# A hybrid transformer block with latent attention, convolution, DFT mixing and FFN

A Trainium2 kernel in Tile, and a series of changes to it. Each change is traced through the code, then its result is given.

The kernel splits float32 operands into a `hi` and a `lo` float32r part and builds most products from three matmuls, as in `mm3`, accumulating in PSUM. Attention runs over four pairs of heads: the generator `prep` builds `qT`, `kT`, `vv` and `qsc` for one pair in steps, while the loop over `i` runs `scores`, `transp` and `weigh` for the pair before it and resumes the generator with `next(nxt, None)`. The feed-forward part streams 512-row by 256-column weight chunks through `load_w` and `form_w`, and multiplies them either quarter by quarter in `plain` or through seven combined forms in `products`. Tiles come from tagged pools with a fixed number of slots. The framework derives the waits between engines from the order in which the code writes and reads each tile, and `manual_schedule` fixes the issue order in some sections.

## The inputs

The reference program's inputs, by name, type and shape:

~~~text
x: float32 [1, 512, 2048]
c: float32 [1, 2048]
ctx: float32 [1, 256, 2048]
c_ctx: float32 [2048]
w_ada: float32 [1, 2048, 12288]
b_ada: float32 [1, 12288]
norm_mix: float32 [1, 2048]
norm_ffn: float32 [1, 2048]
w_in: float32 [1, 2048, 9024]
b_gate: float32 [1, 6144]
q_a_norm: float32 [1, 512]
kv_a_norm: float32 [1, 256]
w_uq: float32 [1, 512, 1536]
w_ukv: float32 [1, 256, 2048]
q_norm: float32 [1, 192]
k_norm: float32 [1, 192]
w_f_out: float32 [1, 512, 2048]
w_mla_out: float32 [1, 1024, 2048]
conv_w: float32 [1, 3, 512]
w_conv_out: float32 [1, 512, 2048]
w_out: float32 [1, 2048, 2048]
w_ffn_gate: float32 [1, 2048, 5632]
w_ffn_up: float32 [1, 2048, 5632]
w_ffn_down: float32 [1, 5632, 2048]
~~~

## The kernel

This version passes the check below. Parts that the changes do not touch are left out, as marked.

~~~python
import math
from contextlib import ExitStack
import concourse.bass as bass
import concourse.tile as tile
from concourse import mybir
from concourse.masks import make_identity
from concourse._compat import with_exitstack
F32 = mybir.dt.float32
F32R = mybir.dt.float32r
BF16 = mybir.dt.bfloat16
AF = mybir.ActivationFunctionType
ALU = mybir.AluOpType
AX = mybir.AxisListType
PS = bass.MemoryType.PSUM
DR = bass.MemoryType.DRAM
P = 128
T = 512
D = 2048
KT = D // P
NCTX = 256
DFF = 5632
H = 8
NOPE = 128
ROPE = 64
KEYS = T + NCTX
OFF_CQ, OFF_CKV, OFF_CX, OFF_CB, OFF_CC, OFF_G = 512, 1024, 1344, 1856, 2368, 2880
EPS = 1e-6
@with_exitstack
def hybrid_block(ctx: ExitStack, tc: tile.TileContext, I, out):
# ... lines 30 to 33 left out
    const = ctx.enter_context(tc.tile_pool(name="const", bufs=1))
    tmp = ctx.enter_context(tc.tile_pool(name="tmp", bufs=3))
    small = ctx.enter_context(tc.tile_pool(name="small", bufs=2))
    ypool = ctx.enter_context(tc.tile_pool(name="ypool", bufs=8))
    dram = ctx.enter_context(tc.tile_pool(name="dram", bufs=1, space=DR))
    padr = ctx.enter_context(tc.tile_pool(name="padr", bufs=1, side="right"))
    for pool, n in ((const, 56), (padr, 56)):
        pad = pool.tile([P, n], F32, name="pad")
        nc.gpsimd.memset(pad, 0.0)
    def t2(name="t2"):
        return tmp.tile([P, 512], F32, tag="t2", name=name)
    def yt(name, dt):
        return ypool.tile([P, 2, 512], dt, tag="yt", name=name)
    def tk(t):
        return slice(t * P, (t + 1) * P)
    def split_load(src, a, n):
        raw = stage.tile([P, a, n], F32, tag="raw", name="raw")
        nc.sync.dma_start(raw, src)
        hi = stage.tile([P, a, n], F32R, tag="whi", name="whi")
        lo = stage.tile([P, a, n], F32R, tag="wlo", name="wlo")
        nc.scalar.copy(hi, raw)
        nc.vector.tensor_tensor(lo, raw, hi.bitcast(F32), op=sub)
        return hi, lo
    def wblk(w, k0, nk, c0, n):
        return split_load(w[k0 * P:(k0 + nk) * P, c0:c0 + n].rearrange("(k p) n -> p k n", p=P), nk, n)
    def mm3(ps, a, b, start, stop):
        nc.tensor.matmul(ps, a[0], b[0], start=start, stop=False)
        nc.tensor.matmul(ps, a[1], b[0], start=False, stop=False)
        nc.tensor.matmul(ps, a[0], b[1], start=False, stop=stop)
    def split_to(hi, lo, src):
        nc.scalar.copy(hi, src)
        nc.vector.tensor_tensor(lo, src, hi.bitcast(F32), op=sub)
    ident = const.tile([P, P], F32, name="ident")
    make_identity(nc, ident)
    ones = const.tile([P, P], F32, name="ones")
    nc.vector.memset(ones, 1.0)
    mhalf = const.tile([P, 8], F32, name="mhalf")
    nc.vector.memset(mhalf, -0.5)
    cols = const.tile([P, P], F32, name="cols")
    cols2 = const.tile([P, P], F32, name="cols2")
    C_C, C_CC, C_NM, C_NF, C_BG, C_QA, C_KVA, C_QN, C_KN = 0, 16, 32, 48, 64, 112, 116, 118, 119
    C2_BA, C2_CW = 0, 96
    def rsq(dst, v):
        nc.gpsimd.tensor_tensor(dst, v, mhalf[:, :v.shape[-1]], op=ALU.pow)
    silc = const.tile([P, 32], F32, name="silc")
    modc = const.tile([P, 4, 16], F32, name="modc")
    a2 = const.tile([P, 16], F32, name="a2")
    AL = const.tile([P, KT, 2], F32, name="AL")
    SH = const.tile([P, KT, 2], F32, name="SH")
    gqk = const.tile([P, 1], F32, name="gqk")
    st_q = const.tile([P, 4], F32, name="st_q")
    rcq = const.tile([P, 4], F32, name="rcq")
    rcq2 = const.tile([P, 4], F32, name="rcq2")
    st_kv = const.tile([P, 6], F32, name="st_kv")
    rkv = const.tile([P, 6], F32, name="rkv")
    rkv2 = const.tile([P, 6], F32, name="rkv2")
    krss = const.tile([P, 6], F32, name="krss")
    krot = const.tile([P, 6, ROPE], F32, name="krot")
    spx = [dram.tile([P, 2, 512], F32, name=f"spx{i}") for i in range(8)]
    spa = [dram.tile([P, 512], F32, name=f"spa{i}") for i in range(KT)]
    spg = [dram.tile([P, 512], F32, name=f"spg{i}") for i in range(KT)]
    spn = [[dram.tile([P, 2, 512], F32, name=f"spn{c}_{i}") for i in range(8)] for c in range(3)]
    spf = [dram.tile([P, 4, 256], F32, name=f"spf{i}") for i in range(DFF // 256)]
    actx = ExitStack()
    actp = actx.enter_context(tc.tile_pool(name="act1", bufs=16, reuse_waits="tile"))
    stage = actx.enter_context(tc.tile_pool(name="stage1", bufs=3, reuse_waits="tile"))
    sx = ExitStack()
    spool = sx.enter_context(tc.tile_pool(name="spool", bufs=6, reuse_waits="tile"))
    rx = ExitStack()
    rawpool = rx.enter_context(tc.tile_pool(name="rawpool", bufs=5, side="right", reuse_waits="tile"))
    psx = ExitStack()
    psp = psx.enter_context(tc.tile_pool(name="ps0", bufs=5, space=PS, reuse_waits="tile"))
    def bank(tag, name, bufs):
        return psp.tile([P, 512], F32, tag=tag, name=name, bufs=bufs)
    def act(name, dt):
        return actp.tile([P, 2, 512], dt, tag="act", name=name)
    order = ExitStack()
    order.enter_context(tc.manual_schedule(engines={mybir.EngineType.SP}))
    xs = small.tile([P, 4, 2], F32, name="xs", bufs=1)
    xT = [yt(f"xT{i}", F32) for i in range(8)]
    def load_tok(src, nt, half, ss, poolf):
        r = []
        for t in range(nt):
            x = poolf()
            nc.sync.dma_start(x, src[t * P:(t + 1) * P, half * 1024:(half + 1) * 1024])
            r.append(x)
        tok_stats(r, half, ss)
        return r
    def tok_stats(r, half, ss):
        for t, x in enumerate(r):
            junk = tmp.tile([P, 1024], BF16, tag="junk", name="junk", bufs=1)
            nc.scalar.activation(junk, x, AF.Square, accum_out=ss[:, t, half:half + 1])
    xr_ = [load_tok(I["x"][0], 4, 0, xs, lambda: spool.tile([P, 1024], F32, tag="s", name="xtok")),
           load_tok(I["x"][0], 4, 1, xs, lambda: actp.tile([P, 1024], F32, tag="act", name="xtok"))]
    rows = t2("rows")
    rows2 = t2("rows2")
    def load_rows(dst, r0, ap, n):
        (nc.scalar if dst is rows else nc.gpsimd).dma_start(dst[r0:r0 + n, :P], ap)
# ... lines 132 to 142 left out
    def x_tr(half):
        r = xr_[half]
        for k in range(8):
            kt = half * 8 + k
            pt = bank("tp", "ptx", 2)
            for t in range(4):
                nc.tensor.transpose(pt[:, t * P:(t + 1) * P], r[t][:, k * P:(k + 1) * P], ident)
            if half == 0 or k % 2 == 0:
                nc.vector.tensor_copy(xT[kt // 2][:, kt % 2], pt)
            else:
                nc.scalar.copy(xT[kt // 2][:, kt % 2], pt)
# ... lines 154 to 162 left out
    cst = [actp.tile([P, 8, P], F32R, tag="act", name=f"cst{i}") for i in range(2)]
# ... lines 164 to 170 left out
    def bcast_rows(dst, rs, n):
        pt = bank("tp", "ptb", 2)
        for t in range(n):
            dg = small.tile([P, P], F32, tag="dg", name="dg", bufs=2)
            nc.vector.tensor_scalar(dg, ident, rs[:, t:t + 1], None, op0=mul)
            nc.tensor.matmul(pt[:, t * P:(t + 1) * P], ones, dg, start=True, stop=True)
        nc.vector.tensor_copy(dst, pt[:, :n * P])
    def row_rstd(ss, n, width):
        ms = small.tile([P, 8], F32, tag="ms", name="ms")
        nc.vector.tensor_tensor(ms[:, :n], ss[:, :, 0], ss[:, :, 1], op=add)
        nc.vector.tensor_scalar(ms[:, :n], ms[:, :n], 1.0 / width, EPS, op0=mul, op1=add)
        rs = small.tile([P, 8], F32, tag="rs", name="rs")
        rsq(rs[:, :n], ms[:, :n])
        return rs
    rbc = spool.tile([P, 512], F32, tag="rbc", name="rbc", bufs=1)
# ... lines 186 to 190 left out
    rbc_c = spool.tile([P, NCTX], F32, tag="rbcc", name="rbc_c", bufs=1)
    POOL_UNITS = (0, 2, 4)
    fps = [bank("ps", f"fps{t}", 5) for t in range(4)]
    fq = []
    def f_step(n=1):
        for _ in range(n):
            if fq:
                c, j, t, fw = fq.pop(0)
                mm3(fps[t], (hh[c][:, j, tk(t)], hl[c][:, j, tk(t)]), fw,
                    c == 0 and j == 0, c == 7 and j == 1)
    for c in range(8):
        gv = bank("gv", "gv", 1) if c % 2 else bank("ps", "gv", 5)
        late = []
        for k2 in range(8):
            if k2 % 2:
                raw = stage.tile([P, 2, 2, 256], F32, tag="raw", name="raws")
            else:
                raw = rawpool.tile([P, 2, 2, 256], F32, tag="raws", name="raws", bufs=4)
# ... lines 209 to 212 left out
            hi = stage.tile([P, 2, 512], F32R, tag="whi", name="whi")
            lo = stage.tile([P, 2, 512], F32R, tag="wlo", name="wlo")
# ... lines 215 to 233 left out
        gs = small.tile([P, 4, 2, 2], F32, tag="gs", name="gs")
        nc.vector.tensor_copy(gs.rearrange("p a b c -> p (a b c)"), pt[:, :16])
        g2 = small.tile([P, 4, 2], F32, tag="g2", name="g2")
# ... lines 237 to 252 left out
        rawf = stage.tile([P, 2, 512], F32, tag="raw", name="rawf")
        nc.sync.dma_start(rawf, w_in[2 * c * P:2 * (c + 1) * P, 0:512].rearrange("(k p) n -> p k n", p=P))
        for j in range(2):
            fhi = rawpool.tile([P, 512], F32R, tag="fhi", name="fhi", bufs=3)
            flo = rawpool.tile([P, 512], F32R, tag="flo", name="flo", bufs=3)
# ... lines 258 to 260 left out
    Fh = [spool.tile([P, 2, 512], F32R, tag="s", name=f"Fh{i}") for i in range(2)]
    Fl = [spool.tile([P, 2, 512], F32R, tag="s", name=f"Fl{i}") for i in range(2)]
    for t in range(4):
        split_to(Fh[t // 2][:, t % 2], Fl[t // 2][:, t % 2], fps[t])
    def hk(kt, sl=slice(None)):
        return hh[kt // 2][:, kt % 2, sl], hl[kt // 2][:, kt % 2, sl]
    mod_steps = []
    mod_acc = [None]
    def mod_step(b, kt):
        raw = rpool_m.tile([P, 1024], F32, tag="mraw", name="mraw")
        nc.sync.dma_start(raw, w_ada[kt * P:(kt + 1) * P, 2 * D + b * 1024:2 * D + (b + 1) * 1024])
        if kt == 0:
            mod_acc[0] = apool.tile([P, 1024], F32, tag="macc", name="macc", bufs=1)
# ... lines 274 to 276 left out
        if kt == KT - 1:
            acc = mod_acc[0]
            pt = bank("tp", "ptm", 2)
            hi = stage.tile([P, 2, 512], F32R, tag="whi", name="mhi")
            lo = stage.tile([P, 2, 512], F32R, tag="wlo", name="mlo")
# ... lines 282 to 297 left out
    def mods(n=1):
        for _ in range(n):
            if mod_steps:
                mod_step(*mod_steps.pop(0))
    rx.close()
    cqx = ExitStack()
    cqp = cqx.enter_context(tc.tile_pool(name="cqp", bufs=4, side="right", reuse_waits="tile"))
    cqr = [spool.tile([P, 2, 512], F32, tag="s", name=f"cqr{i}") for i in range(2)]
    ctok = [[None, None], [None, None]]
    cqps = [bank("ps", f"cqp{t}", 5) for t in range(4)]
    for k2 in range(8):
        w = wblk(w_in, 2 * k2, 2, OFF_CQ, 512)
        nc.sync.dma_start(spx[k2], xT[k2])
        if 2 <= k2 < 6:
            i, t = (k2 - 2) // 2, k2 % 2
            ctok[i][t] = ypool.tile([P, 1024], F32, tag="yt", name="ctok")
# ... lines 314 to 318 left out
    for t in range(4):
        junk = tmp.tile([P, 1024], BF16, tag="junk", name="junk", bufs=1)
# ... lines 321 to 325 left out
    cqT = [[cqp.tile([P, 512], F32R, tag="cq3", name=f"cqT{j}{s}", bufs=8) for s in range(2)] for j in range(4)]
# ... lines 327 to 334 left out
    cs = small.tile([P, 2, 2], F32, name="cs", bufs=1)
# ... lines 336 to 338 left out
    for q in range(4):
        hch[q] = ypool.tile([P, 4, NCTX], F32R, tag="yt", name=f"hch{q}")
        hcl[q] = ypool.tile([P, 4, NCTX], F32R, tag="yt", name=f"hcl{q}")
# ... lines 342 to 364 left out
    kvr = [spool.tile([P, 3, 320], F32, tag="s", name=f"kvr{i}") for i in range(2)]
    for t in range(6):
        junk = tmp.tile([P, 1024], BF16, tag="junk", name="junk", bufs=1)
# ... lines 368 to 372 left out
    psp = psx.enter_context(tc.tile_pool(name="ps1", bufs=6, space=PS, reuse_waits="tile"))
    gx = ExitStack()
    gpool = gx.enter_context(tc.tile_pool(name="gpool", bufs=8, side="right", reuse_waits="tile"))
# ... lines 376 to 379 left out
    def rope_tables(pool, gain, name):
        cs = t2("rcs")[:, :256].rearrange("p (t s f) -> p t s f", t=4, s=2)
        nc.sync.dma_start(cs, I["rope"].rearrange("(t p) (s f) -> p t s f", p=P, s=2))
        gb = const.tile([P, ROPE], F32, name="gb" + name)
        nc.sync.dma_start(gb, gain[0, NOPE:].partition_broadcast(P))
        C = pool.tile([P, 4, ROPE], F32, tag="C" + name, name="C" + name, bufs=1)
        S = pool.tile([P, 4, ROPE], F32, tag="S" + name, name="S" + name, bufs=1)
        g1 = gb[:, 0:32].unsqueeze(1).broadcast_to([P, 4, 32])
        g2 = gb[:, 32:64].unsqueeze(1).broadcast_to([P, 4, 32])
        nc.vector.tensor_tensor(C[:, :, :32], cs[:, :, 0], g1, op=mul)
        nc.vector.tensor_tensor(C[:, :, 32:], cs[:, :, 0], g2, op=mul)
        nc.vector.scalar_tensor_tensor(S[:, :, :32], cs[:, :, 1], -1.0, g2, op0=mul, op1=mul)
        nc.vector.tensor_tensor(S[:, :, 32:], cs[:, :, 1], g1, op=mul)
        return C, S, gb
    Ck, Sk, gk = rope_tables(gpool, I["k_norm"], "k")
    for t in range(6):
        kr = kvr[t // 3][:, t % 3, 256:320]
        if t < 4:
            a = small.tile([P, 2, ROPE], F32, tag="ra", name="ra")
            b = small.tile([P, 2, ROPE], F32, tag="rb", name="rb")
# ... lines 400 to 405 left out
    ckvT = [[cqp.tile([P, KEYS], F32R, tag="cq2", name=f"ckvT{j}{s}", bufs=4) for s in range(2)] for j in range(2)]
# ... lines 407 to 416 left out
    TH = T // 2 + 2
    G = [ypool.tile([P, 2, 2, 272], F32R, tag="yt", name=f"G{g}")[:, :, :, :TH] for g in range(4)]
# ... lines 419 to 446 left out
    rpool_m = rmx.enter_context(tc.tile_pool(name="mraw", bufs=3, reuse_waits="tile"))
    kv0p = cqx.enter_context(tc.tile_pool(name="kv0p", bufs=2, side="right", reuse_waits="tile"))
    ax = ExitStack()
    apool = ax.enter_context(tc.tile_pool(name="apool", bufs=2, side="right", reuse_waits="tile"))
    sel = apool.tile([P, 2, P], F32R, tag="sel", bufs=1, name="sel")
    nc.gpsimd.memset(sel.bitcast(F32), 0.0)
    for i in range(2):
        nc.scalar.copy(sel[:, i, i:i + 1], ones[:, :1])
    def proj_pair(w, c0, nkt, rhs, name, side=0):
        pp = [bank("ps", name, 6) for _ in range(2)]
        for k0 in range(0, nkt, 4):
            ww = wblk(w, k0, 4, c0, 256)
            mods(side)
            for k in range(4):
                kt = k0 + k
                for n in range(2):
                    mm3(pp[n], (ww[0][:, k, tk(n)], ww[1][:, k, tk(n)]), rhs(kt), kt == 0, kt == nkt - 1)
        return pp
    vTh = [yt(f"vTh{i}", F32R) for i in range(2)]
    vTl = [yt(f"vTl{i}", F32R) for i in range(2)]
    for i in range(2):
# ... lines 468 to 470 left out
        for n in range(2):
            ct = 2 * i + n
            wv = [cols2[:, C2_CW + 4 * k + ct:C2_CW + 4 * k + ct + 1] for k in range(3)]
            uu = apool.tile([P, 512], F32, tag="cu", name="cu", bufs=2)
            yy = apool.tile([P, 512], F32, tag="cy", name="cy", bufs=2)
# ... lines 476 to 485 left out
    def fk(kt):
        return fTh[kt // 2][:, kt % 2], fTl[kt // 2][:, kt % 2]
    def vk(kt):
        return vTh[kt // 2][:, kt % 2], vTl[kt // 2][:, kt % 2]
    def gate(b, j, n, pp):
        s = apool.tile([P, 512], F32, tag="sg", name="sg", bufs=4)
        nc.scalar.activation(s, pp, AF.Sigmoid, bias=cols[:, C_BG + b * 16 + 2 * j + n:C_BG + b * 16 + 2 * j + n + 1])
        return s
    for j in range(8):
# ... lines 495 to 503 left out
        for n in range(2):
            nc.vector.tensor_tensor(s2[n], s2[n], yc[n], op=mul)
            nc.gpsimd.tensor_tensor(s0[n], s0[n], s2[n], op=add)
            nc.sync.dma_start(spa[2 * j + n], s0[n])
        g1 = proj_pair(w_in, OFF_G + D + c0, KT, hk, "pg1", 1)
        for n in range(2):
            s1 = gate(1, j, n, g1[n])
            nc.sync.dma_start(spg[2 * j + n], s1)
    mods(200)
    raw = stage.tile([P, 2, 512], F32, tag="raw", name="raw")
    nc.sync.dma_start(raw, w_ukv[:, :512].rearrange("(k p) n -> p k n", p=P))
    kv0 = [kv0p.tile([P, 2, 512], F32R, tag="kv0", name=f"kv0{s}", bufs=2) for s in range(2)]
    split_to(kv0[0], kv0[1], raw)
    ax.close()
    rmx.close()
    actx.close()
    psx.close()
    bx = ExitStack()
    bpool = bx.enter_context(tc.tile_pool(name="bpool", bufs=4, reuse_waits="tile"))
    stage = bx.enter_context(tc.tile_pool(name="stageb", bufs=2, reuse_waits="tile"))
    rpool = bx.enter_context(tc.tile_pool(name="rpool", bufs=2, side="right", reuse_waits="tile"))
    psx = ExitStack()
    psp = psx.enter_context(tc.tile_pool(name="ps2", bufs=2, space=PS, reuse_waits="tile"))
    Cq, Sq, _ = rope_tables(rpool, I["q_norm"], "q")
    heads, attn = {}, []
    def prep(hp):
        W = {}
        def raw_load(w, k0, c0, n):
            raw = stage.tile([P, 2, n], F32, tag="raw", name="raw")
            nc.sync.dma_start(raw, w[k0 * P:(k0 + 2) * P, c0:c0 + n].rearrange("(k p) n -> p k n", p=P))
            return raw
        def split_raw(raw, n):
            hi = stage.tile([P, 2, n], F32R, tag="whi", name="whi")
            lo = stage.tile([P, 2, n], F32R, tag="wlo", name="wlo")
            split_to(hi, lo, raw)
            return hi, lo
        R = {} if hp == 0 else {"kv": raw_load(w_ukv, 0, hp * 512, 512)}
        R[0] = raw_load(w_uq, 0, hp * 384, 384)
        yield
        kT = [bpool.tile([P, 4, KEYS], F32R, tag="kT", name=f"kT{s}") for s in range(2)]
        vv = [[bpool.tile([P, 3, 2, P], F32R, tag="vh", name=f"vh{u}"),
               kv0p.tile([P, 3, 2, P], F32R, tag="kv0", name=f"vl{u}", bufs=2) if hp == H // 2 - 1
               else ypool.tile([P, 3, 2, P], F32R, tag="yt", name=f"vl{u}")] for u in range(2)]
        qT = [bpool.tile([P, 4 - 2 * s, 512], F32R, tag=f"qT{s}", name=f"qT{s}", bufs=2) for s in range(2)]
        sq = small.tile([P, 4, 2], F32, tag="sq", name="sq")
        qsc = small.tile([P, 4, 2], F32, tag="qsc", name="qsc")
        heads[hp] = (qT, kT, vv, qsc)
        def kv_mm(t):
            kvw = W["kv"]
            if hp == 0 and t % 2:
                ps = psp.tile([P, 2, 512], F32, tag="sc", name="kvps", bufs=2)[:, 0]
            else:
                ps = bank("mm", "kvps", 2)
            for kt in range(2):
                mm3(ps, (ckvT[kt][0][:, tk(t)], ckvT[kt][1][:, tk(t)]), (kvw[0][:, kt], kvw[1][:, kt]), kt == 0, kt == 1)
            p3 = ps.rearrange("p (h s d) -> p h s d", h=2, s=2)
            ss = small.tile([P, 2], F32, tag="kss", name="kss")
            junk = tmp.tile([P, 1024], BF16, tag="junk", name="junk", bufs=1)
            for h in range(2):
                nc.scalar.activation(junk[:, :P], p3[:, h, 0], AF.Square, accum_out=ss[:, h:h + 1])
            nc.gpsimd.tensor_scalar(ss, ss, rkv2[:, t:t + 1], krss[:, t:t + 1], op0=mul, op1=add)
            rk = small.tile([P, 2], F32, tag="rk", name="rk")
            rsq(rk, ss)
            vh, vl = vv[t // 3][0][:, t % 3], vv[t // 3][1][:, t % 3]
            nc.scalar.activation(vh, p3[:, :, 1], AF.Copy, scale=rkv[:, t:t + 1])
            nc.vector.scalar_tensor_tensor(vl, p3[:, :, 1], rkv[:, t:t + 1], vh.bitcast(F32), op0=mul, op1=sub)
            kn = small.tile([P, 2], F32, tag="kn", name="kn")
            nc.gpsimd.tensor_scalar(kn, rk, rkv[:, t:t + 1], None, op0=mul)
            return t, p3, rk, kn
        def kv_scale(t, p3, rk, kn):
            ks = t2("ks")
            for h in range(2):
                nc.scalar.activation(ks[:, tk(h)], p3[:, h, 0], AF.Copy, scale=kn[:, h:h + 1])
                nc.gpsimd.tensor_scalar(ks[:, 256 + P * h:256 + P * h + P].rearrange("p (u d) -> p u d", u=2),
                                        krot[:, t].unsqueeze(1).broadcast_to([P, 2, ROPE]), rk[:, h:h + 1], None, op0=mul)
            return ks
        def kv_tr(t, ks):
            pt = bank("tp", "ptk", 2)
            for i in range(4):
                nc.tensor.transpose(pt[:, tk(i)], ks[:, tk(i)], ident)
            pn = pt[:, :256].rearrange("p (a b) -> p a b", a=2)
            kh, kl = kT[0][:, :2, tk(t)], kT[1][:, :2, tk(t)]
            nc.scalar.activation(kh, pn, AF.Copy, scale=gqk)
            nc.vector.scalar_tensor_tensor(kl, pn, gqk, kh.bitcast(F32), op0=mul, op1=sub)
            split_to(kT[0][:, 2:, tk(t)], kT[1][:, 2:, tk(t)], pt[:, 256:].rearrange("p (a b) -> p a b", a=2))
        def q_mm(t):
            if hp == 0 and t % 2:
                ps = psp.tile([P, 2, 512], F32, tag="sc", name="qps", bufs=2)[:, 0]
            else:
                ps = bank("mm", "qps", 2)
            for kt in range(4):
                w = W["q"][kt // 2]
                mm3(ps[:, :384], (cqT[kt][0][:, tk(t)], cqT[kt][1][:, tk(t)]), (w[0][:, kt % 2], w[1][:, kt % 2]), kt == 0, kt == 3)
            p3 = ps[:, :384].rearrange("p (h d) -> p h d", h=2)
            junk = tmp.tile([P, 1024], BF16, tag="junk", name="junk", bufs=1)
            for h in range(2):
                nc.scalar.activation(junk[:, :192], p3[:, h], AF.Square, accum_out=sq[:, t, h:h + 1])
            qs = t2("qs")
            nc.scalar.copy(qs[:, :256].rearrange("p (h d) -> p h d", h=2), p3[:, :, :NOPE])
            ra = small.tile([P, 2, ROPE], F32, tag="ra", name="ra")
            rb = small.tile([P, 2, ROPE], F32, tag="rb", name="rb")
            x1, x2 = p3[:, :, 128:160], p3[:, :, 160:192]
            nc.vector.tensor_tensor(ra, p3[:, :, 128:192], Cq[:, t].unsqueeze(1).broadcast_to([P, 2, ROPE]), op=mul)
            nc.vector.tensor_tensor(rb[:, :, :32], x2, Sq[:, t, :32].unsqueeze(1).broadcast_to([P, 2, 32]), op=mul)
            nc.vector.tensor_tensor(rb[:, :, 32:], x1, Sq[:, t, 32:].unsqueeze(1).broadcast_to([P, 2, 32]), op=mul)
            nc.vector.tensor_tensor(qs[:, 256:].rearrange("p (h u d) -> p h u d", h=2, u=2),
                                    ra.unsqueeze(2).broadcast_to([P, 2, 2, ROPE]),
                                    rb.unsqueeze(2).broadcast_to([P, 2, 2, ROPE]), op=add)
            return qs
        def q_tr(t, qs):
            pt = bank("tp", "ptq", 2)
            for i in range(4):
                nc.tensor.transpose(pt[:, tk(i)], qs[:, tk(i)], ident)
            p4 = pt.rearrange("p (a b) -> p a b", a=4)
            nc.scalar.copy(qT[0][:, :, tk(t)], p4)
            nc.vector.tensor_tensor(qT[1][:, :, tk(t)], p4[:, :2], qT[0][:, :2, tk(t)].bitcast(F32), op=sub)
            nc.vector.tensor_tensor(qT[0][64:, 2:, tk(t)], p4[64:, 2:], qT[0][64:, 2:, tk(t)].bitcast(F32), op=sub)
            if t == 3:
                for u in range(4):
                    nc.vector.tensor_scalar(sq[:, u], sq[:, u], rcq2[:, u:u + 1], EPS, op0=mul, op1=add)
                rsq(qsc.rearrange("p a b -> p (a b)"), sq.rearrange("p a b -> p (a b)"))
                for u in range(4):
                    nc.vector.tensor_scalar(qsc[:, u], qsc[:, u], rcq[:, u:u + 1], 192.0 ** -0.5, op0=mul, op1=mul)
        W["kv"] = kv0 if hp == 0 else split_raw(R["kv"], 512)
        yield
        prev = None
        for t in range(6):
            if prev is not None:
                ks = kv_scale(*prev)
            yield
            new = kv_mm(t)
            if prev is not None:
                kv_tr(t - 1, ks)
            prev = new
            if t == 4:
                W["q"] = [split_raw(R[0], 384)]
            if t == 5:
                R[1] = raw_load(w_uq, 2, hp * 384, 384)
            yield
        for t in range(4):
            if t == 0:
                ks = kv_scale(*prev)
                W["q"].append(split_raw(R[1], 384))
            yield
            new = q_mm(t)
            if t == 0:
                kv_tr(5, ks)
            else:
                q_tr(t - 1, prev)
            prev = new
            yield
        q_tr(3, prev)
    def scores(i):
        hp, h, qt = i // 8, i // 4 % 2, i % 4
        qT, kT, vv, qsc = heads[hp]
        sc = psp.tile([P, 2, 512], F32, tag="sc", name="sc", bufs=2)
        for half in range(2):
            ksl = slice(384 * half, 384 * half + 384)
            o = sc[:, half, :384]
            mm3(o, (qT[0][:, h, tk(qt)], qT[1][:, h, tk(qt)]), (kT[0][:, h, ksl], kT[1][:, h, ksl]), True, False)
            for s in range(2):
                nc.tensor.matmul(o, qT[0][:, 2 + h, tk(qt)], kT[s][:, 2 + h, ksl], start=False, stop=s == 1)
        s3 = sc[:, :, :384]
        mx = small.tile([P, 1], F32, tag="mx", name="mx")
        nc.vector.reduce_max(mx, s3, axis=AX.XY)
        nb = small.tile([P, 1], F32, tag="nb", name="nb")
        nc.vector.tensor_scalar(nb, mx, qsc[:, qt, h:h + 1], -1.0, op0=mul, op1=mul)
        pr = rpool.tile([P, 2, 384], F32, tag="pr", name="pr")
        sm = small.tile([P, 1], F32, tag="sm", name="sm")
        nc.scalar.activation(pr, s3, AF.Exp, bias=nb, scale=qsc[:, qt, h:h + 1], accum_out=sm)
        return pr, sm
    def divide(pr, sm):
        ri = small.tile([P, 1], F32, tag="ri", name="ri")
        nc.vector.reciprocal(ri, sm)
        nc.vector.tensor_scalar(pr, pr, ri, None, op0=mul)
        return pr
    def transp(i, pr, PT):
        for half in range(2):
            pt = bank("tp", "ptp", 2)
            for b in range(3):
                nc.tensor.transpose(pt[:, tk(b)], pr[:, half, tk(b)], ident)
            p3t = pt[:, :384].rearrange("p (a b) -> p a b", a=3)
            split_to(PT[half][0][:, :, tk(i % 2)], PT[half][1][:, :, tk(i % 2)], p3t)
    def weigh(i, PT):
        hp, h, qp = i // 8, i // 4 % 2, i % 4 // 2
        vv = heads[hp][2]
        if hp == len(attn):
            attn.append((yt(f"ath{hp}", F32R), yt(f"atl{hp}", F32R)))
        av = bank("mm", "avps", 2)
        for kt in range(6):
            v = vv[kt // 3]
            mm3(av[:, :256], (v[0][:, kt % 3, h], v[1][:, kt % 3, h]), (PT[kt // 3][0][:, kt % 3], PT[kt // 3][1][:, kt % 3]),
                kt == 0, kt == 5)
        o = slice(256 * qp, 256 * qp + 256)
        split_to(attn[hp][0][:, h, o], attn[hp][1][:, h, o], av[:, :256])
    for _ in prep(0):
        pass
    NI = 4 * H
    nxt = prep(1)
    next(nxt)
    PTs = {}
    order = ExitStack()
    order.enter_context(tc.manual_schedule())
    prs = {0: divide(*scores(0))}
    for i in range(NI):
        if i % 2 == 0:
            PTs[i // 2] = [[rpool.tile([P, 3, 256], F32R, tag=f"PT{s}", name=f"PT{s}", bufs=3) for s in range(2)]
                           for _ in range(2)]
        ahead = scores(i + 1) if i + 1 < NI else None
        if i % 2 == 0 and i > 0:
            weigh(i - 1, PTs.pop(i // 2 - 1))
        next(nxt, None)
        transp(i, prs.pop(i), PTs[i // 2])
        for _ in range(3 if i % 8 in (1, 3, 5, 6) else 1):
            next(nxt, None)
        if i % 8 == 7 and i // 8 + 2 < H // 2:
            nxt = prep(i // 8 + 2)
            next(nxt)
        if ahead:
            prs[i + 1] = divide(*ahead)
    weigh(NI - 1, PTs.pop(NI // 2 - 1))
    order.close()
    psx.close()
    bx.close()
    cqx.close()
    act2x = ExitStack()
    actp = act2x.enter_context(tc.tile_pool(name="act2", bufs=16, reuse_waits="tile"))
    stage = act2x.enter_context(tc.tile_pool(name="stage2", bufs=3, reuse_waits="tile"))
    ex = ExitStack()
    ep = ex.enter_context(tc.tile_pool(name="ep1", bufs=2, side="right", reuse_waits="tile"))
    psx = ExitStack()
    psp = psx.enter_context(tc.tile_pool(name="ps3", bufs=6, space=PS, reuse_waits="tile"))
    def ak(kt):
        return attn[kt // 2][0][:, kt % 2], attn[kt // 2][1][:, kt % 2]
    mh, ml = [], []
    for j in range(8):
        mh.append(act(f"mh{j}", F32R))
        ml.append(act(f"ml{j}", F32R))
        ld = []
        for n in range(2):
            g = ep.tile([P, 512], F32, tag="lg", name="lg", bufs=4)
            a = ep.tile([P, 512], F32, tag="la", name="la", bufs=4)
            nc.sync.dma_start(g, spg[2 * j + n])
            nc.sync.dma_start(a, spa[2 * j + n])
            ld.append((g, a))
        ym = proj_pair(I["w_mla_out"][0], 256 * j, 8, ak, "pym")
        for n in range(2):
# ... lines 751 to 754 left out
    def mk(kt):
        return mh[kt // 2][:, kt % 2], ml[kt // 2][:, kt % 2]
    ex.close()
    MS = (0, 3, 2, 5, 4, 6, 1)
    FO = (0, 2, 6, 4, 3, 1, 5)
    wg, wu, wd = I["w_ffn_gate"][0], I["w_ffn_up"][0], I["w_ffn_down"][0]
    NP = DFF // 256
    CH = ((0, 8), (8, 8), (16, 6))
    wx = ExitStack()
    wpool = wx.enter_context(tc.tile_pool(name="wforms", bufs=3, side="right", reuse_waits="tile"))
    raws, forms = {}, {}
    seq = [[("u" if w else "g", j, "h", (wg, wu)[w], 0, 8) for w in (0, 1)] for j in range(NP)]
    seq = [seq[0]] + [[b] for p in seq[1:] for b in p]
    for q, (p0, n_p) in enumerate(CH):
        seq += [[(q, j, q, wd, 2 * p0, n_p)] for j in range(8)]
    G = []
    for bs in seq:
        G += [(b, c) for c in range(bs[0][5] // 2) for b in bs]
    PL = 12
    def is_plain(i):
        return i < PL or G[i][0][0] not in ("g", "u")
    def load_w(i):
        if i < len(G):
            (_, j, _, w, r0, _), c = G[i]
            r0 = (r0 + 4 * c) * P
            raws[i] = wpool.tile([P, 2, 4, P], F32, tag="raw", name="raw", bufs=2)
            nc.sync.dma_start(raws[i].rearrange("p u (b q) n -> p (u b) (q n)", b=2),
                              w[r0:r0 + 4 * P, 256 * j:256 * j + 256].rearrange("(k p) n -> p k n", p=P))
    def form_w(i):
        if i < len(G):
            r = raws.pop(i)
            hi = wpool.tile([P, 2, 7, P], F32R, tag="fhi", name="whi")
            lo = wpool.tile([P, 2, 7, P], F32R, tag="flo", name="wlo")
            forms[i] = (hi, lo)
            if is_plain(i):
                split_to(hi[:, :, 0:4], lo[:, :, 0:4], r)
                return
            f = wpool.tile([P, 2, 4, P], F32, tag="wsum", name="wsum", bufs=2)
            nc.gpsimd.tensor_tensor(f[:, :, 0:2], r[:, :, 1:3], r[:, :, 3:4].broadcast_to([P, 2, 2, P]), op=add)
            nc.gpsimd.tensor_tensor(f[:, :, 2], f[:, :, 0], r[:, :, 2], op=add)
            nc.gpsimd.tensor_tensor(f[:, :, 3], f[:, :, 2], r[:, :, 0], op=add)
            split_to(hi[:, :, 0:3], lo[:, :, 0:3], r[:, :, 0:3])
            split_to(hi[:, :, 3:7], lo[:, :, 3:7], f)
    ex = ExitStack()
    ep = ex.enter_context(tc.tile_pool(name="ep2", bufs=2, side="right", reuse_waits="tile"))
    xa = [None] * 8
    sqa = ep.tile([P, 512], F32, tag="sqa", name="sqa", bufs=1)
    nc.vector.scalar_tensor_tensor(a2, modc[:, 2], 1.0, cols[:, C_NF:C_NF + 16], op0=add, op1=mul)
    pms = bank("tp", "pms", 2)
    def mk(kt):
        return mh[kt // 2][:, kt % 2], ml[kt // 2][:, kt % 2]
    def sumsq(s, start, stop):
        for t in range(4):
            nc.tensor.matmul(pms[:, t:t + 1], s[:, tk(t)], ones[:, :1], start=start and t == 0, stop=stop and t == 3)
    order = ExitStack()
    for j in range(8):
        xr = ep.tile([P, 2, 512], F32, tag="xr", name="xr", bufs=1)
        nc.sync.dma_start(xr, spx[j])
        if j == 7:
            sumsq(sqa, True, False)
        po = proj_pair(I["w_out"][0], 256 * j, KT, mk, "pwo")
        xn = ep.tile([P, 2, 512], F32, tag="xn", name="xn", bufs=1)
        xa[j] = yt(f"xa{j}", F32)
        if j == 7:
            order.enter_context(tc.manual_schedule())
            load_w(3)
            load_w(4)
        for n in range(2):
            kt = 2 * j + n
            nc.vector.scalar_tensor_tensor(xn[:, n], po[n], modc[:, 0, kt:kt + 1], xr[:, n], op0=mul, op1=add)
            if kt == 0:
                nc.scalar.activation(sqa, xn[:, n], AF.Square)
            else:
                s = t2("sq2")
                nc.scalar.activation(s, xn[:, n], AF.Square)
                if j < 7:
                    nc.gpsimd.tensor_tensor(sqa, sqa, s, op=add)
                else:
                    sumsq(s, False, n == 1)
        for n in range(2):
            nc.scalar.activation(xa[j][:, n], xn[:, n], AF.Copy, scale=a2[:, 2 * j + n:2 * j + n + 1])
        nc.sync.dma_start(spn[0][j], xn)
        if j in (3, 4, 5):
            load_w(j - 3)
            form_w(j - 3)
    ms = small.tile([P, 8], F32, tag="ms", name="ms")
    nc.vector.tensor_scalar(ms[:, :4], pms[:, :4], 1.0 / D, EPS, op0=mul, op1=add)
    rs = small.tile([P, 8], F32, tag="rs", name="rs")
    rsq(rs[:, :4], ms[:, :4])
    rb2 = bank("tp", "ptb", 2)
    for t in range(4):
        dg = ep.tile([P, P], F32, tag="dg2", name="dg2", bufs=4)
        nc.vector.tensor_scalar(dg, ident, rs[:, t:t + 1], None, op0=mul)
        nc.tensor.matmul(rb2[:, tk(t)], ones, dg, start=True, stop=True)
    rbs = tmp.tile([P, 512], F32, tag="junk", name="rbs", bufs=1)
    def norm(c, rb):
        h = xa[c]
        if c == 0:
            for j in range(2):
                nc.vector.tensor_tensor(h[:, j], h[:, j], rb, op=mul)
        else:
            nc.vector.tensor_tensor(h, h, rb.unsqueeze(1).broadcast_to([P, 2, 512]), op=mul)
        for j in range(2):
            nc.scalar.activation(h[:, j], h[:, j], AF.Identity, bias=modc[:, 1, 2 * c + j:2 * c + j + 1])
    norm(0, rb2)
    nc.scalar.copy(rbs, rb2)
    ex.close()
    psx.close()
    act2x.close()
    mx_ = ExitStack()
    mpool = mx_.enter_context(tc.tile_pool(name="mpool", bufs=8, reuse_waits="tile"))
    psx = ExitStack()
    psp = psx.enter_context(tc.tile_pool(name="ps4", bufs=2, space=PS, reuse_waits="tile"))
    mv, arr = {}, {}
    def load_a(q, p):
        arr[q, p] = yt("araw", F32).rearrange("p a (b n) -> p (a b) n", b=2)
        nc.sync.dma_start(arr[q, p], spf[CH[q][0] + p])
    def form_a(q, p):
        m = mv[q, p] = mpool.tile([P, 2, 7, 256], F32R, tag="mv", name=f"mv{p}")
        split_to(m[:, 0, 0:4], m[:, 1, 0:4], arr.pop((q, p)))
    def form_h(p):
        b = xa[p].rearrange("p k (h t) -> p (k h) t", h=2)
        m = mv["h", p] = mpool.tile([P, 2, 7, 256], F32R, tag="mv", name=f"mv{p}")
        if p == 0:
            for j in range(2):
                split_to(m[:, 0, 2 * j:2 * j + 2], m[:, 1, 2 * j:2 * j + 2], b[:, 2 * j:2 * j + 2])
        else:
            split_to(m[:, 0, 0:4], m[:, 1, 0:4], b)
        if p < 6:
            norm(p + 2, rbs)
    def form_hs(p):
        b = xa[p].rearrange("p k (h t) -> p (k h) t", h=2)
        m = mv["h", p]
        ta = t2("ta").rearrange("p (a n) -> p a n", a=2)
        tb = t2("tb")[:, :256]
        nc.gpsimd.tensor_tensor(ta, b[:, 3:4].broadcast_to([P, 2, 256]), b[:, 1:3], op=sub)
        nc.vector.tensor_tensor(tb, b[:, 1], ta[:, 1], op=sub)
        nc.vector.tensor_tensor(b[:, 0], b[:, 0], tb, op=sub)
        split_to(m[:, 0, 4:6], m[:, 1, 4:6], ta)
        split_to(m[:, 0, 6], m[:, 1, 6], tb)
    def form_h0(p):
        b = xa[p].rearrange("p k (h t) -> p (k h) t", h=2)
        split_to(mv["h", p][:, 0, 3], mv["h", p][:, 1, 3], b[:, 0])
    def plain(sp, hi, lo, q, c, n_p):
        for u in range(2):
            m = mv[q, 2 * c + u]
            for k in range(2):
                for n in range(2):
                    w = 2 * k + n
                    mm3(sp[:, 2 * n:2 * n + 2].rearrange("p a n -> p (a n)"), (hi[:, u, w], lo[:, u, w]),
                        [m[:, x, 2 * k:2 * k + 2].rearrange("p a n -> p (a n)") for x in range(2)],
                        c + u + k == 0, 2 * c + u + 1 == n_p and k == 1)
    def products(sp, hi, lo, q, c, n_p):
        for u in range(2):
            m = mv[q, 2 * c + u]
            first, last = c + u == 0, 2 * c + u == n_p - 1
            for f in FO:
                o = sp[:, f]
                nc.tensor.matmul(o, hi[:, u, f], m[:, 0, MS[f]], start=first and f % 2 == 0, stop=False, skip_group_check=True)
                nc.tensor.matmul(o, lo[:, u, f], m[:, 0, MS[f]], start=False, stop=False, skip_group_check=True)
                nc.tensor.matmul(o, hi[:, u, f], m[:, 1, MS[f]], start=False, stop=last, skip_group_check=True)
    def recombine(sp, out):
        wk = yt("wk", F32).rearrange("p a (b n) -> p (a b) n", b=2)
        nc.scalar.copy(wk[:, 0], sp[:, 2])
        nc.vector.tensor_tensor(wk[:, 1], sp[:, 5], wk[:, 0], op=sub)
        nc.vector.tensor_tensor(wk[:, 2:4], sp[:, 3:5], wk[:, 1:2].broadcast_to([P, 2, 256]), op=add)
        nc.vector.tensor_tensor(out[:, 0], sp[:, 0], wk[:, 0], op=add)
        nc.vector.tensor_tensor(out[:, 1], sp[:, 6], wk[:, 2], op=sub)
        nc.vector.tensor_tensor(out[:, 2], sp[:, 1], wk[:, 3], op=add)
        nc.vector.tensor_tensor(out[:, 3], sp[:, 4], wk[:, 2], op=add)
    halves = {}
    def load_x(kind, j):
        xds[j] = yt("xd", F32)
        nc.sync.dma_start(xds[j], spn[kind][j])
    def close_block(kind, j, sp, last):
        pl = sp[:, 0:4]
        if kind in ("g", "u"):
            if kind == "u" and j == 0:
                o = pl
            elif kind == "g" and j == 0:
                o = wpool.tile([P, 2, 4, P], F32, tag="wsum", name="fo", bufs=2).rearrange("p u q n -> p (u q n)") \
# ... lines 936 to 975 left out
    def at(i, *w):
        beside.setdefault(i, []).append(w)
# ... lines 978 to 992 left out
    for i, (b, c) in enumerate(G):
# ... lines 994 to 1001 left out
        if c == 0:
            sps[b[:2]] = psp.tile([P, 8, 256], F32, tag="sp", name="pf" + {"g": "g", "u": "u"}.get(b[0], "d"))
# ... lines 1004 to 1019 left out
_INS = ["x", "c", "ctx", "c_ctx", "w_ada", "b_ada", "norm_mix", "norm_ffn", "w_in", "b_gate", "q_a_norm", "kv_a_norm",
        "w_uq", "w_ukv", "q_norm", "k_norm", "w_f_out", "w_mla_out", "conv_w", "w_conv_out", "w_out",
        "w_ffn_gate", "w_ffn_up", "w_ffn_down"]
def _tables():
    import numpy as np
    t = np.arange(T)
    inv = (np.float32(10000.0) ** (-np.arange(16, dtype=np.float32) / np.float32(16))).astype(np.float32)
    ang = np.concatenate([(t // 64)[:, None].astype(np.float32) * inv, (t % 64)[:, None].astype(np.float32) * inv], axis=1)
    rope = np.concatenate([np.cos(ang), np.sin(ang)], axis=1).astype(np.float32)
    a = 2 * np.pi * ((t[:, None] * np.arange(T // 2 + 2)[None]) % T) / T
    dft_t = np.stack([np.cos(a), np.sin(a)]).astype(np.float32)
    n = np.arange(P)
    b = 2 * np.pi * ((n[:, None] * n[None]) % P) / P
    dft_c = (np.stack([np.cos(b), np.sin(b)]) / math.sqrt(T * P)).astype(np.float32)
    return {"rope": rope, "dft_t": dft_t, "dft_c": dft_c}
def kernel(**inputs):
# ... lines 1036 to 1044 left out
    for name, v in given.items():
        a = _np.ascontiguousarray(v)
        arrays[f"in_{name}_dram"] = a
        aps[name] = nc.dram_tensor(f"in_{name}_dram", a.shape, _mybir.dt.from_np(a.dtype), kind="ExternalInput").ap()
    o = nc.dram_tensor("out_0_dram", (T, D), _mybir.dt.from_np(_np.dtype("float32")), kind="ExternalOutput").ap()
# ... lines 1050 to 1054 left out
~~~

## The check

Each version is built for the chip and then run in the instruction-level simulator with its race detector on. The run must end, and the outputs must be finite and agree with the reference within bounds. A version can fail by a data race (a PSUM bank conflict among them), a semaphore race, a deadlock, NaN or inf, wrong values, a read of memory that it has not written, or a refusal by the build. The simulator fills memory that was never written with NaN and refuses most reads of bytes that still belong to an earlier tile. Tile gives a tile its slot at its first write; tiles of one tag take their slots in the order in which the code first writes them, while other ready work may be reordered; a deadlock over slots is found when the kernel is built.

## Change 1, to the kernel above

~~~diff
--- before.py
+++ after.py
@@ -527,19 +527,6 @@
     Cq, Sq, _ = rope_tables(rpool, I["q_norm"], "q")
     heads, attn = {}, []
     def prep(hp):
-        W = {}
-        def raw_load(w, k0, c0, n):
-            raw = stage.tile([P, 2, n], F32, tag="raw", name="raw")
-            nc.sync.dma_start(raw, w[k0 * P:(k0 + 2) * P, c0:c0 + n].rearrange("(k p) n -> p k n", p=P))
-            return raw
-        def split_raw(raw, n):
-            hi = stage.tile([P, 2, n], F32R, tag="whi", name="whi")
-            lo = stage.tile([P, 2, n], F32R, tag="wlo", name="wlo")
-            split_to(hi, lo, raw)
-            return hi, lo
-        R = {} if hp == 0 else {"kv": raw_load(w_ukv, 0, hp * 512, 512)}
-        R[0] = raw_load(w_uq, 0, hp * 384, 384)
-        yield
         kT = [bpool.tile([P, 4, KEYS], F32R, tag="kT", name=f"kT{s}") for s in range(2)]
         vv = [[bpool.tile([P, 3, 2, P], F32R, tag="vh", name=f"vh{u}"),
                kv0p.tile([P, 3, 2, P], F32R, tag="kv0", name=f"vl{u}", bufs=2) if hp == H // 2 - 1
@@ -548,7 +535,10 @@
         sq = small.tile([P, 4, 2], F32, tag="sq", name="sq")
         qsc = small.tile([P, 4, 2], F32, tag="qsc", name="qsc")
         heads[hp] = (qT, kT, vv, qsc)
+        W = {}
         def kv_mm(t):
+            if t == 0:
+                W["kv"] = kv0 if hp == 0 else wblk(w_ukv, 0, 2, hp * 512, 512)
             kvw = W["kv"]
             if hp == 0 and t % 2:
                 ps = psp.tile([P, 2, 512], F32, tag="sc", name="kvps", bufs=2)[:, 0]
@@ -569,8 +559,6 @@
             nc.vector.scalar_tensor_tensor(vl, p3[:, :, 1], rkv[:, t:t + 1], vh.bitcast(F32), op0=mul, op1=sub)
             kn = small.tile([P, 2], F32, tag="kn", name="kn")
             nc.gpsimd.tensor_scalar(kn, rk, rkv[:, t:t + 1], None, op0=mul)
-            return t, p3, rk, kn
-        def kv_scale(t, p3, rk, kn):
             ks = t2("ks")
             for h in range(2):
                 nc.scalar.activation(ks[:, tk(h)], p3[:, h, 0], AF.Copy, scale=kn[:, h:h + 1])
@@ -587,6 +575,8 @@
             nc.vector.scalar_tensor_tensor(kl, pn, gqk, kh.bitcast(F32), op0=mul, op1=sub)
             split_to(kT[0][:, 2:, tk(t)], kT[1][:, 2:, tk(t)], pt[:, 256:].rearrange("p (a b) -> p a b", a=2))
         def q_mm(t):
+            if t == 0:
+                W["q"] = [wblk(w_uq, 2 * i, 2, hp * 384, 384) for i in range(2)]
             if hp == 0 and t % 2:
                 ps = psp.tile([P, 2, 512], F32, tag="sc", name="qps", bufs=2)[:, 0]
             else:
@@ -624,35 +614,16 @@
                 rsq(qsc.rearrange("p a b -> p (a b)"), sq.rearrange("p a b -> p (a b)"))
                 for u in range(4):
                     nc.vector.tensor_scalar(qsc[:, u], qsc[:, u], rcq[:, u:u + 1], 192.0 ** -0.5, op0=mul, op1=mul)
-        W["kv"] = kv0 if hp == 0 else split_raw(R["kv"], 512)
+        prev = None
+        for mmf, trf, n in ((kv_mm, kv_tr, 6), (q_mm, q_tr, 4)):
+            for t in range(n):
+                r = mmf(t)
+                if prev is not None:
+                    prev[0](*prev[1:])
+                prev = (trf, t, r)
+                yield
+        prev[0](*prev[1:])
         yield
-        prev = None
-        for t in range(6):
-            if prev is not None:
-                ks = kv_scale(*prev)
-            yield
-            new = kv_mm(t)
-            if prev is not None:
-                kv_tr(t - 1, ks)
-            prev = new
-            if t == 4:
-                W["q"] = [split_raw(R[0], 384)]
-            if t == 5:
-                R[1] = raw_load(w_uq, 2, hp * 384, 384)
-            yield
-        for t in range(4):
-            if t == 0:
-                ks = kv_scale(*prev)
-                W["q"].append(split_raw(R[1], 384))
-            yield
-            new = q_mm(t)
-            if t == 0:
-                kv_tr(5, ks)
-            else:
-                q_tr(t - 1, prev)
-            prev = new
-            yield
-        q_tr(3, prev)
     def scores(i):
         hp, h, qt = i // 8, i // 4 % 2, i % 4
         qT, kT, vv, qsc = heads[hp]
@@ -671,8 +642,6 @@
         pr = rpool.tile([P, 2, 384], F32, tag="pr", name="pr")
         sm = small.tile([P, 1], F32, tag="sm", name="sm")
         nc.scalar.activation(pr, s3, AF.Exp, bias=nb, scale=qsc[:, qt, h:h + 1], accum_out=sm)
-        return pr, sm
-    def divide(pr, sm):
         ri = small.tile([P, 1], F32, tag="ri", name="ri")
         nc.vector.reciprocal(ri, sm)
         nc.vector.tensor_scalar(pr, pr, ri, None, op0=mul)
@@ -699,30 +668,24 @@
     for _ in prep(0):
         pass
     NI = 4 * H
-    nxt = prep(1)
-    next(nxt)
+    nxt = iter(())
     PTs = {}
-    order = ExitStack()
-    order.enter_context(tc.manual_schedule())
-    prs = {0: divide(*scores(0))}
+    prs = {0: scores(0)}
     for i in range(NI):
+        if i % 8 == 0 and i // 8 + 1 < H // 2:
+            nxt = prep(i // 8 + 1)
         if i % 2 == 0:
             PTs[i // 2] = [[rpool.tile([P, 3, 256], F32R, tag=f"PT{s}", name=f"PT{s}", bufs=3) for s in range(2)]
                            for _ in range(2)]
-        ahead = scores(i + 1) if i + 1 < NI else None
+        if i + 1 < NI:
+            prs[i + 1] = scores(i + 1)
         if i % 2 == 0 and i > 0:
             weigh(i - 1, PTs.pop(i // 2 - 1))
+        transp(i, prs.pop(i), PTs[i // 2])
         next(nxt, None)
-        transp(i, prs.pop(i), PTs[i // 2])
-        for _ in range(3 if i % 8 in (1, 3, 5, 6) else 1):
+        if i % 8 in (1,3,5,6):
             next(nxt, None)
-        if i % 8 == 7 and i // 8 + 2 < H // 2:
-            nxt = prep(i // 8 + 2)
-            next(nxt)
-        if ahead:
-            prs[i + 1] = divide(*ahead)
     weigh(NI - 1, PTs.pop(NI // 2 - 1))
-    order.close()
     psx.close()
     bx.close()
     cqx.close()
~~~

The change drops the early weight loads, the split kv_scale and divide steps and the manual schedule from the attention loop, loading weights inside kv_mm and q_mm and re-pacing prep. Two things are to be checked: whether prep issues q_tr(3) for a head pair before scores first reads that pair's qT and qsc, and whether the two stage slots of raw, whi and wlo suffice for wblk's loads.

Each of the first ten resumptions of `prep` runs one `mmf(t)` and, after the first, the transpose of the step before it. Six kv steps and four q steps end in ten yields, so `q_tr(3)` is the closing `prev[0](*prev[1:])` of the eleventh resumption. The generator is bound at `i % 8 == 0` and resumed 1, 2, 1, 2, 1, 2, 2 times for `i % 8` from 0 to 6, which is eleven. `scores(i + 1)` first enters the next pair at the top of `i % 8 == 7`. The writes of `qT` and `qsc` therefore precede their first read in the code, and the reads wait for them.

`split_load` uses the rebound `stage`, two slots per tag. The kv load takes one `whi` and one `wlo`, last read by `kv_mm(5)`. The two loads in `q_mm(0)` take the free slot and then that one, whose readers stand earlier. The next pair's kv load waits only for matmuls up to `q_mm(3)`. Each `raw` is finished after its copy and subtraction. Every slot wait points back to earlier work, so no circle forms.

Verdict: it passes the check.

Result: the version passed the check.

## Change 2, on top of change 1

~~~diff
--- before.py
+++ after.py
@@ -810,17 +810,13 @@
         nc.vector.tensor_scalar(dg, ident, rs[:, t:t + 1], None, op0=mul)
         nc.tensor.matmul(rb2[:, tk(t)], ones, dg, start=True, stop=True)
     rbs = tmp.tile([P, 512], F32, tag="junk", name="rbs", bufs=1)
+    nc.scalar.copy(rbs, rb2)
     def norm(c, rb):
         h = xa[c]
-        if c == 0:
-            for j in range(2):
-                nc.vector.tensor_tensor(h[:, j], h[:, j], rb, op=mul)
-        else:
-            nc.vector.tensor_tensor(h, h, rb.unsqueeze(1).broadcast_to([P, 2, 512]), op=mul)
+        nc.vector.tensor_tensor(h, h, rb.unsqueeze(1).broadcast_to([P, 2, 512]), op=mul)
         for j in range(2):
             nc.scalar.activation(h[:, j], h[:, j], AF.Identity, bias=modc[:, 1, 2 * c + j:2 * c + j + 1])
     norm(0, rb2)
-    nc.scalar.copy(rbs, rb2)
     ex.close()
     psx.close()
     act2x.close()
~~~

The change copies rb2 into rbs before norm(0, rb2) rather than after it, and lets norm multiply both halves of xa[0] in one broadcast instruction. Two things are to be checked: whether the broadcast view of rb2 in PSUM gives both halves of h the same 512 columns, and whether rbs, in the junk slot, holds the finished rb2 before norm(c, rbs) reads it.

`rb2` is one PSUM bank of 512 float32 columns, filled by four finished matmuls on disjoint `tk(t)` columns. `rb.unsqueeze(1).broadcast_to([P, 2, 512])` adds a free dimension of two that steps by zero, and dim 0 stays the partitions, so `h[:, 0]` and `h[:, 1]` meet the same 512 columns. The Trainium skill's PSUM page allows a VectorE instruction one tensor input from PSUM; here `h` is in SBUF and only `rb` is in PSUM. The two `Identity` activations read `h` after this write.

`rbs` takes the single `junk` slot, 2 KiB per partition, the size of a `[P, 1024]` BF16 tile. The earlier `junk` tiles in `prep` are only written, by `Square` activations traced long before. `nc.scalar.copy(rbs, rb2)` reads what the four matmuls wrote and so waits for them, and each `norm(p + 2, rbs)` in `form_h` waits for the copy.

The copy and the multiply both only read `rb2`, so their order changes no value. The framework keeps ScalarE and VectorE apart on the bank, and `psx.close()` stands after both.

Verdict: it passes the check.

Result: the version passed the check.

## Change 3, on top of change 1

~~~diff
--- before.py
+++ after.py
@@ -527,6 +527,19 @@
     Cq, Sq, _ = rope_tables(rpool, I["q_norm"], "q")
     heads, attn = {}, []
     def prep(hp):
+        W = {}
+        def raw_load(w, k0, c0, n):
+            raw = stage.tile([P, 2, n], F32, tag="raw", name="raw")
+            nc.sync.dma_start(raw, w[k0 * P:(k0 + 2) * P, c0:c0 + n].rearrange("(k p) n -> p k n", p=P))
+            return raw
+        def split_raw(raw, n):
+            hi = stage.tile([P, 2, n], F32R, tag="whi", name="whi")
+            lo = stage.tile([P, 2, n], F32R, tag="wlo", name="wlo")
+            split_to(hi, lo, raw)
+            return hi, lo
+        R = {} if hp == 0 else {"kv": raw_load(w_ukv, 0, hp * 512, 512)}
+        R[0] = raw_load(w_uq, 0, hp * 384, 384)
+        yield
         kT = [bpool.tile([P, 4, KEYS], F32R, tag="kT", name=f"kT{s}") for s in range(2)]
         vv = [[bpool.tile([P, 3, 2, P], F32R, tag="vh", name=f"vh{u}"),
                kv0p.tile([P, 3, 2, P], F32R, tag="kv0", name=f"vl{u}", bufs=2) if hp == H // 2 - 1
~~~

The change puts raw_load, split_raw, early weight loads into R and a first yield back at the head of prep, leaving the rest of prep as it was. Two things are to be checked: whether the raw tiles held in R give up their two stage slots to wblk's loads, and whether prep still issues q_tr(3) before scores reads the next pair's qsc.

For pairs 1 to 3 `R` receives two `raw` tiles, which is both slots of that tag in `stage`. Each is written by its `nc.sync.dma_start` and touched by nothing else: `split_raw` is never called and `R` is not read again. A tile's release depends on its accessors, not on the Python reference, so each slot is free once its DMA has landed. As far as the tiles in `R` go, the `raw` tiles that `wblk` asks for later wait only for those DMAs, and no circle forms.

The head of `prep` now ends in a yield of its own. The first resumption stops there, the next ten run `kv_mm(0)` to `q_mm(3)`, and `q_tr(3)` belongs to the twelfth. The loop resumes the generator 1, 2, 1, 2, 1, 2, 2 times for `i % 8` from 0 to 6, eleven in all.

At `i == 7`, `prs[i + 1] = scores(i + 1)` comes before `next(nxt, None)`. `scores(8)` finds `kT` complete and `qT` written at `tk(0)`, then computes `nb` from `qsc[:, qt, h:h + 1]`. The writes of `qsc` stand under `if t == 3` in `q_tr`, in the resumption still to come, so the read meets memory that nothing has written.

Verdict: it reads memory that it has not written, or goes out of bounds.

Result: the version read memory that it had not written, or went out of bounds.

~~~text
RuntimeError: Attempt to read data for sbuf tensor qsc_8149 (id: 1239) accessed memory that's uninitialized
~~~

## Change 4, on top of change 1

~~~diff
--- before.py
+++ after.py
@@ -746,18 +746,15 @@
     def form_w(i):
         if i < len(G):
             r = raws.pop(i)
-            hi = wpool.tile([P, 2, 7, P], F32R, tag="fhi", name="whi")
-            lo = wpool.tile([P, 2, 7, P], F32R, tag="flo", name="wlo")
-            forms[i] = (hi, lo)
-            if is_plain(i):
-                split_to(hi[:, :, 0:4], lo[:, :, 0:4], r)
-                return
             f = wpool.tile([P, 2, 4, P], F32, tag="wsum", name="wsum", bufs=2)
             nc.gpsimd.tensor_tensor(f[:, :, 0:2], r[:, :, 1:3], r[:, :, 3:4].broadcast_to([P, 2, 2, P]), op=add)
             nc.gpsimd.tensor_tensor(f[:, :, 2], f[:, :, 0], r[:, :, 2], op=add)
             nc.gpsimd.tensor_tensor(f[:, :, 3], f[:, :, 2], r[:, :, 0], op=add)
+            hi = wpool.tile([P, 2, 7, P], F32R, tag="fhi", name="whi")
+            lo = wpool.tile([P, 2, 7, P], F32R, tag="flo", name="wlo")
             split_to(hi[:, :, 0:3], lo[:, :, 0:3], r[:, :, 0:3])
             split_to(hi[:, :, 3:7], lo[:, :, 3:7], f)
+            forms[i] = (hi, lo)
     ex = ExitStack()
     ep = ex.enter_context(tc.tile_pool(name="ep2", bufs=2, side="right", reuse_waits="tile"))
     xa = [None] * 8
~~~

The change removes the is_plain branch from form_w, so every weight block gets the wsum sums and all seven forms, with hi and lo allocated afterwards. Two things are to be checked: whether the two wsum slots serve both f on every block and fo without a circular wait, and whether entries 0 to 3 of hi and lo hold the quarters of r that plain multiplies.

`f` is written by three adds and read by the last `split_to`, all inside one `form_w` call, so it gives its `wsum` slot back when that call's work is done. While `fo` holds one slot, successive `f` tiles can pass through the other. The `hi` and `lo` that the split waits for have three slots per tag, freed by matmuls of earlier blocks. This place forms no circle.

`plain` multiplies entry `w = 2 * k + n` of `hi` and `lo`, for `w` from 0 to 3: row block `k`, column half `n`. `load_w` lays `r` out in that order. Entries 0 to 2 are still `r[:, :, 0:3]`, but entries 3 to 6 now come from `f`, and `f[:, :, 0]` is `r[:, :, 1]` plus `r[:, :, 3]`.

At `k == 1`, `n == 1` the matmul therefore adds quarter 1, which belongs to row block 0, times the activations of row block 1 into `sp[:, 2:4]`. The down chunks are plain, since `form_a` fills only entries 0 to 3 of their `mv`. The second 128 columns of each 256-column output block receive this foreign product, and the values are wrong.

Verdict: it gives wrong values.

Result: the version gave wrong values.

~~~text
output 0 (1, 512, 2048): relative error 7.772e-02 (under 2e-2 is asked for); farthest at (0, 0, 733): -1.9015116691589355 for 0.19149598479270935
~~~
